# A change to a kernel

A Trainium2 kernel in Tile for eight cores. Each change is traced through the code before it is run; then its result is given, and at the end why.

## The inputs

From the reference program:

~~~python
D_MODEL = 1024
BATCH = 1
SEQ = 256
DEPTH = 1
HEAD_DIM = 64
SB_HEADS = 8
SB_WIDTH = SB_HEADS * HEAD_DIM
RWKV_HEADS = 8
RWKV_WIDTH = RWKV_HEADS * HEAD_DIM
DECAY_RANK = 64
ICLR_RANK = 64
GATE_RANK = 128
RWKV_COLS = 3 * RWKV_WIDTH + DECAY_RANK + ICLR_RANK + GATE_RANK
IN_COLS = 3 * SB_WIDTH + RWKV_COLS + 2 * D_MODEL
PLE_DIM = 256
N_EXPERTS = 32
TOP_K = 4
EXPERT_HIDDEN = D_MODEL
SWIGLU_LIMIT = 7.0
SWIGLU_ALPHA = 1.702
Q_BLOCK = 128
MOE_BLOCK = 256
RMS_EPS = 1e-5
GN_EPS = 64e-5
kernel_name = "hybrid_stickbreak_rwkv7_moe_block"
_drawn_inputs = setup_float32
def setup_float32(seed: int = 0) -> dict:
    key = jax.random.key(0)
    ks = jax.random.split(key, 32)
    L, D, E, F = DEPTH, D_MODEL, N_EXPERTS, EXPERT_HIDDEN
    nrm = lambda k, shape, s: jax.random.normal(k, shape, jnp.float32) * s
    return {
        "x": nrm(ks[0], (BATCH, SEQ, D), 1.0),
        "p": nrm(ks[1], (L, BATCH, SEQ, PLE_DIM), 1.0),
        "mix_norm_g": 1.0 + nrm(ks[2], (L, D), 0.02),
        "w_in": nrm(ks[3], (L, D, IN_COLS), D ** -0.5),
        "rwkv_mu": jax.random.uniform(ks[4], (L, RWKV_COLS), jnp.float32),
        "rwkv_w0": jax.random.uniform(ks[5], (L, RWKV_WIDTH), jnp.float32, -4.0, 1.0),
        "rwkv_w_up": nrm(ks[6], (L, DECAY_RANK, RWKV_WIDTH), 0.5 * DECAY_RANK ** -0.5),
        "rwkv_a0": nrm(ks[7], (L, RWKV_WIDTH), 0.1),
        "rwkv_a_up": nrm(ks[8], (L, ICLR_RANK, RWKV_WIDTH), ICLR_RANK ** -0.5),
        "rwkv_g_up": nrm(ks[9], (L, GATE_RANK, RWKV_WIDTH), GATE_RANK ** -0.5),
        "rwkv_k_k": 0.85 + nrm(ks[10], (L, RWKV_WIDTH), 0.05),
        "rwkv_k_a": 1.0 + nrm(ks[11], (L, RWKV_WIDTH), 0.05),
        "rwkv_r_k": nrm(ks[12], (L, RWKV_HEADS, HEAD_DIM), 0.1),
        "rwkv_lnx_w": 1.0 + nrm(ks[13], (L, RWKV_WIDTH), 0.02),
        "rwkv_lnx_b": nrm(ks[14], (L, RWKV_WIDTH), 0.01),
        "w_out_a": nrm(ks[15], (L, SB_WIDTH, D), SB_WIDTH ** -0.5),
        "w_out_b": nrm(ks[16], (L, RWKV_WIDTH, D), RWKV_WIDTH ** -0.5),
        "w_out": nrm(ks[17], (L, D, D), D ** -0.5),
        "ffn_norm_g": 1.0 + nrm(ks[18], (L, D), 0.02),
        "router_w": nrm(ks[19], (L, D, E), D ** -0.5),
        "router_b": nrm(ks[20], (L, E), 0.01),
        "exp_w1": nrm(ks[21], (L, E, D, 2 * F), D ** -0.5),
        "exp_b1": nrm(ks[22], (L, E, 2 * F), 0.01),
        "exp_w2": nrm(ks[23], (L, E, F, D), F ** -0.5),
        "exp_b2": nrm(ks[24], (L, E, D), 0.01),
        "ple_norm_g": 1.0 + nrm(ks[25], (L, D), 0.02),
        "ple_gate_w": nrm(ks[26], (L, D, D), D ** -0.5),
        "ple_proj_w": nrm(ks[27], (L, PLE_DIM, D), PLE_DIM ** -0.5),
        "final_norm_g": 1.0 + nrm(ks[28], (D,), 0.02),
    }
def setup_float32(seed=0):
    import zlib
    import numpy as np
    out = dict(_drawn_inputs(seed))
    spreads = {}
    factors = {'rwkv_lnx_w': 2.733,
     'rwkv_lnx_b': 8.764,
     'exp_b1': 8.0,
     'exp_b2': 8.0,
     'ple_norm_g': 47.72,
     'final_norm_g': 7.513}
    for name, (base, spread) in spreads.items():
        noise = np.random.default_rng([zlib.crc32(name.encode()), seed]).standard_normal(out[name].shape)
        drawn = base * np.exp(spread * noise) if base else spread * noise
        out[name] = __import__('jax').numpy.asarray(drawn.astype(out[name].dtype))
    for name, factor in factors.items():
        out[name] = (out[name] * factor).astype(out[name].dtype)
    return out
def setup_inputs():
    return {k: jnp.asarray(v).astype(jnp.bfloat16) for k, v in setup_float32(0).items()}
~~~

## The kernel

This version passes the check below. Parts that the changes do not touch are left out, as marked.

~~~python
import numpy as np
import ml_dtypes
import concourse.bass as bass
from concourse import mybir
bf16 = mybir.dt.bfloat16
f32 = mybir.dt.float32
f32r = mybir.dt.float32r
AF = mybir.ActivationFunctionType
OP = mybir.AluOpType
AX = mybir.AxisListType
ALL = ("core_a", "core_b", "hbm")
GROUPS = [list(range(8))]
LNEXP = "natural_log_exp_and_others"
SIGM = "sigmoid_and_others"
CAP = 64
HALF = float(np.exp(-0.5))
# ... lines 17 to 39 left out
def _const_table():
# ... lines 41 to 44 left out
    def add(name, a):
        CONST_COLS[name] = (sum(q.shape[1] for q in parts), a.shape[1])
        parts.append(a.astype(np.float32))
    add("id", np.eye(128))
    add("ones", np.ones((128, 128)))
    add("c64", np.concatenate([(P < Q) & same(64), (P <= Q) & same(64)], 1))
    add("strictU", P < Q)
    add("negtri", -1.0 * (P >= Q))
    add("ul16", np.concatenate([(P < Q) & same(16), (P > Q) & same(16)], 1))
    add("ul32", np.concatenate([(P < Q) & same(32) & ~same(16), (P > Q) & same(32) & ~same(16)], 1))
    add("l64", (P > Q) & same(64) & ~same(32))
    add("qsel", (P % 32) == (Q % 32))
    add("iota", np.broadcast_to(np.arange(64)[None, :], (128, 64)))
# ... lines 58 to 61 left out
def build(tc, ins, outs, dbg=None):
    nc = tc.nc
    V, S, G, T, SP = nc.vector, nc.scalar, nc.gpsimd, nc.tensor, nc.sync
    F = lambda ap: ap.bitcast(f32)
    out = outs[0]
    def show(name, ap):
        if dbg is not None:
            dbg(name, ap)
    S.preload_act_table_set("exp_and_others")
    pid_sp = SP.partition_id()
    pid_v = V.partition_id()
# ... lines 73 to 87 stand in the diff
        xt = [cst.tile([128, 1024], bf16, name=f"xt{i}") for i in range(2)]
        NC1 = CONST_COLS["c64"][0]
        ct = cst.tile([128, CONSTS.shape[1]], bf16, name="ct")
        ctd = nc.inline_tensor(CONSTS, name="consttab")
        SP.dma_start(out=xt[0][:], in_=x_ap[0, 0:128, :])
        S.dma_start(out=ct[:, 0:NC1], in_=ctd[:, 0:NC1])
        SP.dma_start(out=xt[1][:], in_=x_ap[0, 128:256, :])
        row = lambda ap, c=128: ap.rearrange("(r c) -> r c", c=c)
        Rg = cst.tile([8, 128], bf16, name="Rg")
        S.dma_start(out=Rg[:], in_=row(ins["mix_norm_g"][0]))
        def C(name):
            a, n = CONST_COLS[name]
            return ct[:, a : a + n]
        ident = C("id")
        R = cst.tile([32, 128], bf16, name="R")
        G.memset(R[:], 0.0)
        w_in = ins["w_in"]
        W = pa.tile([128, 8, 896], bf16, name="W")
        def wload(dst, src_off, n, dyn=True):
            col = bass.ds(pid_sp * n + src_off, n) if dyn else slice(src_off, src_off + n)
            SP.dma_start(
                out=W[:, :, dst : dst + n],
                in_=w_in[0, :, col].rearrange("(k p) c -> p k c", p=128),
# ... lines 111 to 118 left out
        G.dma_start(out=R[11:13, :], in_=mu[:, 1536:1792].rearrange("o (r c) -> (o r) c", c=128))
        G.dma_start(out=R[13:14, 0:64], in_=ins["rwkv_w0"][:, :])
        G.dma_start(out=R[14:15, 0:64], in_=ins["rwkv_a0"][:, :])
        G.dma_start(out=R[15:16, 0:64], in_=ins["rwkv_k_k"][:, :])
        G.dma_start(out=R[16:17, 0:64], in_=ins["rwkv_k_a"][:, :])
        G.dma_start(out=R[17:18, 0:64], in_=ins["rwkv_r_k"][0])
        waw = pa.tile([128, 64], bf16, name="waw")
        SP.dma_start(out=waw[0:64, :], in_=ins["rwkv_w_up"][0])
        SP.dma_start(out=waw[64:128, :], in_=ins["rwkv_a_up"][0])
# ... lines 128 to 134 left out
        gup = cst.tile([128, 64], bf16, name="gup")
        lnw = cst.tile([128, 2, 64], bf16, name="lnw")
# ... lines 137 to 145 left out
        def late_loads():
            G.dma_start(out=gup[:], in_=ins["rwkv_g_up"][0])
            G.dma_start(out=lnw[:, 0, :], in_=ins["rwkv_lnx_w"][:, :].to_broadcast([128, 64]))
            G.dma_start(out=lnw[:, 1, :], in_=ins["rwkv_lnx_b"][:, :].to_broadcast([128, 64]))
            G.dma_start(out=R2[0:8, :], in_=row(ins["ffn_norm_g"][0]))
            G.dma_start(out=R2[8:16, :], in_=row(ins["ple_norm_g"][0]))
            G.dma_start(out=Wab[0:64], in_=ins["w_out_a"][0].rearrange("(h d) c -> d h c", d=64))
            G.dma_start(out=Wab[64:128], in_=ins["w_out_b"][0].rearrange("(h d) c -> d h c", d=64))
            G.dma_start(out=Wo[:], in_=ins["w_out"][0].rearrange("(r p) c -> p r c", p=128))
            G.dma_start(out=rw[:], in_=ins["router_w"][0])
            G.dma_start(out=rb[:], in_=ins["router_b"][:, :].to_broadcast([128, 32]))
            G.dma_start(out=b1r[:], in_=ins["exp_b1"][0].rearrange("e (f c) -> (e f) c", c=256))
            G.dma_start(out=b2r[:], in_=ins["exp_b2"][0])
            G.dma_start(out=prow[:], in_=ins["p"][0, 0])
            for q in range(4):
                G.dma_start(
                    out=fg[q * 32 : q * 32 + 32, :],
                    in_=ins["final_norm_g"][q * 256 : q * 256 + 256].unsqueeze(0).to_broadcast([32, 256]),
# ... lines 164 to 169 left out
        def load_job(job, pool, slot):
# ... lines 171 to 183 left out
            src = {"w2": ins["exp_w2"][0, e], "ple": ins["ple_gate_w"][0], "prj": ins["ple_proj_w"][0]}[kind]
            for j in range(2):
                r0 = (2 * f + j) * 128
                for h in range(2):
                    SP.dma_start(
                        out=t[:, j, h * 512 : h * 512 + 512], in_=src[r0 : r0 + 128, h * 512 : h * 512 + 512]
# ... lines 190 to 192 left out
            elif kind == "ple":
                plew.append(t)
            else:
                wt2["prj"] = t
        for j_, job in enumerate(jobs[:NA]):
            load_job(job, wpA, j_)
        st.enter_context(tc.manual_schedule(engines={mybir.EngineType.Activation}))
        stP = ExitStack()
        stP.enter_context(tc.manual_schedule(engines={mybir.EngineType.PE}))
        stV = ExitStack()
        stV.enter_context(tc.manual_schedule(engines={mybir.EngineType.DVE}))
        sl = [slice(0, 128), slice(128, 256)]
        z2 = [pa.tile([128, 257], f32, name=f"zz{j}") for j in range(4)]
        eps = cst.tile([128, 2], f32, name="eps")
        c12 = cst.tile([128, 2], f32, name="c12")
        zi = cst.tile([128, 384], bf16, name="zi")
        reset = pa.tile([64, 256], f32, name="reset")
        Pt = cst.tile([64, 4, 65], f32, name="Pt")
        V.memset(eps[:], -0.5)
# ... lines 212 to 217 left out
        V.memset(Pt[:, :, 0:1], 1.0)
        V.memset(c12[:, 0:1], 0.5)
        V.memset(c12[:, 1:2], 64e-5)
        onesr = cst.tile([128, 128], f32r, name="onesr")
        identf = cst.tile([128, 128], f32, name="identf")
        idr = cst.tile([128, 128], f32r, name="idr")
        qsr = cst.tile([128, 128], f32r, name="qsr")
        hi = pa.tile([128, 8, 256], bf16, name="hi")
        hf32 = [pa.tile([128, 2, 256], f32r, name=f"hf{j}", tag="TT", bufs=4) for j in range(4)]
        Wr = pa.tile([128, 8, 320], f32r, name="Wr")
        ssx = pa.tile([128, 2], f32, name="ssx")
        msx = pa.tile([128, 2], f32, name="msx")
        rstd = cst.tile([128, 2], f32, name="rstd")
# ... lines 231 to 241 stand in the diff
                    k = b * 2 + kk_
                    T.transpose(
                        tp[:, kk_ * 256 + i * 128 : kk_ * 256 + i * 128 + 128], xt[i][:, k * 128 : k * 128 + 128], ident
                    )
        S.activation(junk[0][:], xt[0][:], AF.Square, accum_out=ssx[:, 0:1])
        V.tensor_copy(identf[:], ident)
        V.tensor_copy(onesr[:], C("ones"))
        V.tensor_copy(zi[:, 128:256], ident)
        V.tensor_copy(mixg[:], cpg[:, 0:8])
        V.scalar_tensor_tensor(
            junk[1][:], xt[1][:], 1.0, xt[1][:], op0=OP.mult, op1=OP.mult, accum_out=ssx[:, 1:2]
        )
        V.tensor_scalar(msx[:], ssx[:], 1.0 / 1024, 1e-5, op0=OP.mult, op1=OP.add)
        G.tensor_tensor(rstd[:], msx[:], eps[:], op=OP.pow)
# ... lines 256 to 261 stand in the diff
        cols = cst.tile([128, 48], f32, name="cols")
        col = lambda j, n=128: cols[0:n, j : j + 1]
# ... lines 264 to 274 stand in the diff
            V.tensor_scalar(dg[:, i, :], identf[:], rstd[:, i : i + 1], None, op0=OP.mult)
        V.tensor_copy(Wr[:, :, 0:64], W[:, :, 0:64])
        V.tensor_copy(Wr[:, :, 64:128], W[:, :, 64:128])
        o3, o1 = ps(), ps()
        for k in range(8):
            pm_(o3, 192, 128, k, hf32, k, 8)
            if k == 3:
                for i in range(2):
                    mm(rps[:, sl[i]], onesr[:], dg[:, i, :])
        T.transpose(cp[:, 0:32], R[:], ident[0:32, 0:32])
        for k in range(8):
            pm_(o1, 0, 128, k, hf32, k, 8)
        V.tensor_copy(rbc[:], rps[:, 0:256])
        low(0)
        V.tensor_copy(cols[:, 0:32], cp[:, 0:32])
        V.tensor_scalar(om[:], cols[:, 9:18], -1.0, 1.0, op0=OP.mult, op1=OP.add)
        V.tensor_scalar(hc_[:], cols[:, 9:18], 0.5, None, op0=OP.mult)
        def z_of(o, n, j):
            V.tensor_tensor(z2[j][0:n, 1:257], o[0:n, 0:256], rbc[0:n, :], op=OP.mult)
            return z2[j]
        def t_of(z, n, c, j):
            t = pa.tile([128, 256], f32, name=f"t{j}")
            S.activation(t[0:n, :], z[0:n, 1:257], AF.Copy, scale=om[0:n, c - 9 : c - 8])
            return t
        def blend(dst, z, t, c, a, b):
            V.scalar_tensor_tensor(
                dst, z[a:b, 0:256], cols[a:b, c : c + 1], t[a:b, :], op0=OP.mult, op1=OP.add
            )
        f64 = lambda name, dt=f32: pa.tile([64, 256], dt, name=name)
        x3r = pa.tile([128, 256], f32r, name="x3r")
        m3, rT, kT, vT, sgw, aT, L = (f64(n) for n in ("m3", "rT", "kT", "vT", "sgw", "aT", "L"))
        kkr, u, Pi, kh, tb, k2 = (f64(n) for n in ("kkr", "u", "Pi", "kh", "tb", "k2"))
        kq, bt, kt, rk = (f64(n, f32r) for n in ("kq", "bt", "kt", "rk"))
        AR = pa.tile([64, 2, 256], f32r, name="AR")
        ns = pa.tile([128, 2], f32, name="ns")
        nr = pa.tile([128, 2], f32, name="nr")
        dgn = pa.tile([128, 2, 128], f32r, name="dgn")
        ch = lambda ap: ap.rearrange("p (c t) -> p c t", c=4)
        vsb = pa.tile([128, 2, 64], bf16, name="vsb")
        qk = pa.tile([64, 2, 256], bf16, name="qk")
        sgx = pa.tile([128, 256], f32r, name="sgx")
        gab = cst.tile([128, 2, 256], bf16, name="gab")
        tg = cst.tile([128, 2, 256], f32, name="tg")
        sp = pa.tile([128, 3, 128], f32, name="sp")
        sp2 = sp[:].rearrange("p a b -> p (a b)")
        spr = pa.tile([128, 3, 128], f32r, name="spr")
# ... lines 321 to 349 stand in the diff
            for _ in range(n):
                next(wk, None)
        zw = z_of(o3, 128, 2)
        V.tensor_scalar(om2[:], hc_[:, 7:8], -1.0, 1.0, op0=OP.mult, op1=OP.add)
        low(1)
# ... lines 355 to 412 stand in the diff
            mm(pAN[i][:, 128:256], AR[:, 0, sl[i]], bt[:, sl[i]])
            mm(pAN[i][:, 0:128], bt[:, sl[i]], AR[:, 0, sl[i]])
        for i in range(2):
            mm(pAr[i], bt[:, sl[i]], AR[:, 1, sl[i]])
        v3 = [p[:, 0:256].rearrange("p (j t) -> p j t", j=2) for p in pAN]
        m2 = lambda n: C(n).rearrange("p (j t) -> p j t", j=2)
# ... lines 419 to 424 stand in the diff
            mm(p[:, 0:128], NN[i][:, 1, :], NN[i][:, 0, :])
# ... lines 426 to 481 stand in the diff
            p = ps()
# ... lines 483 to 506 stand in the diff
        X = []
        for i in range(2):
# ... lines 509 to 521 stand in the diff
        fill(3)
        Tt = []
        for i in range(2):
            p = ps()
# ... lines 526 to 578 stand in the diff
            mm(o, MT[:, c - 1, :], st_[c][:])
            sn = pa.tile([64, 64], f32r, name=f"st{c+1}")
# ... lines 581 to 586 stand in the diff
                        pr[0:64, 0:256].rearrange("p (i t) -> p i t", i=2)[:, :, c_ * 64 : c_ * 64 + 64],
# ... lines 588 to 593 stand in the diff
        pay1 = cst.tile([128, 256], bf16, name="pay1")
        bst = pa.tile([128, 2, 6], f32, name="bst")
        bag = pa.tile([128, 2, 2], f32, name="bag")
        yv = pa.tile([128, 2, 64], f32, name="yv")
        gr = pa.tile([128, 2], f32, name="gr")
        mm(py[:, 0:64], RW[:, 0, 1, :], st_[1][:], start=False)
        o = py[:, 64:128]
        mm(o, AKT[:, 1, 128:256], TM[:, 1, 2, :], stop=False)
# ... lines 602 to 616 stand in the diff
        S.activation(gr[:], bag[:, :, 1], AF.Ln, bias=c12[:, 1:2])
        S.activation(gr[:], gr[:], AF.Exp, scale=-0.5)
        V.tensor_tensor(spr[:].rearrange("p a b -> p (a b)"), sp2, pz[:, 0:384], op=OP.max)
        for b in (0, 2):
            V.tensor_tensor(spr[:, b, :], F(spr[:, b, :]), C("strictU"), op=OP.mult)
        pc = ps()
        for b, (j, i) in enumerate(blks):
            o = pc[:, b * 128 : b * 128 + 128]
            mm(o, qk[:, 1, sl[j]], qk[:, 0, sl[i]], stop=False)
# ... lines 626 to 637 stand in the diff
            )
# ... lines 639 to 652 stand in the diff
            V.scalar_tensor_tensor(att[:, b, :], att[:, b, :], 1.0, C("strictU"), op0=OP.min, op1=OP.mult)
        pyt = ps()
        for i in range(2):
            T.transpose(pyt[0:64, sl[i]], yv[:, i, :], identf[:])
        po = ps()
        mm(po[0:64, 0:128], vsb[:, 0, :], att[:, 0, :])
        mm(po[0:64, 128:256], vsb[:, 0, :], att[:, 1, :], stop=False)
        mm(po[0:64, 128:256], vsb[:, 1, :], att[:, 2, :], start=False)
# ... lines 661 to 668 stand in the diff
        cp2 = ps(1024, bf16)
        T.transpose(cp2[:, 0:16], R2[:], ident[0:16, 0:16])
        V.tensor_copy(cols[:, 32:48], cp2[:, 0:16])
        stA.close()
        wpB = st.enter_context(tc.sbuf_pool(name="wpB", bufs=1, reuse_waits="tile"))
        for j_, job in enumerate(jobs[NA:], NA):
            slot = j_ % (NA + NB)
            load_job(job, wpA if slot < NA else wpB, slot)
        prj = wt2["prj"]
        stB = ExitStack()
        pbp = stB.enter_context(tc.sbuf_pool(name="pb", bufs=1))
# ... lines 680 to 683 left out
        def gather(dst, src):
            with tc.collective(replica_groups=GROUPS, shared_outs=[dst[:]], sems=1) as cc:
                (recv,) = cc.sems
                inc = cc.remote_dma_broadcast_einops(dst[:], src[:], remote_sem=recv, repeat="R p f -> S p R f")
                cc.wait_inc(recv, inc, acquire=[dst[:]])
# ... lines 689 to 698 left out
        V.tensor_tensor(pay2[:], mga[:], mgb[:], op=OP.add)
# ... lines 700 to 706 left out
        for i in range(2):
            for r in range(8):
                mm(px2[:, i * 128 : i * 128 + 128], all2[:, r, i * 128 : i * 128 + 128], Wo[:, r, :], start=(r == 0), stop=(r == 7))
            V.tensor_tensor(x2t[:, i, :], px2[:, i * 128 : i * 128 + 128], xt[i][:, bass.ds(pid_v * 128, 128)], op=OP.add)
            S.activation(sq[:], x2t[:, i, :], AF.Square, accum_out=p3f[:, i : i + 1])
        V.tensor_copy(pay3[:], fl(x2t[:]))
        pxt = ps()
        for i in range(2):
            T.transpose(pxt[:, i * 128 : i * 128 + 128], x2t[:, i, :], identf[:])
        x2T = pbp.tile([128, 256], f32r, name="x2T")
        S.activation(x2T[:], pxt[:, 0:256], AF.Copy)
        rwg = pbp.tile([128, 32], f32r, name="rwg")
        gown = pbp.tile([128, 1], f32, name="gown")
        V.tensor_copy(gown[:], cols[:, bass.ds(pid_v + 32, 1)])
# ... lines 721 to 732 left out
        V.tensor_reduce(red[:], all3r[:].rearrange("p r f -> p f r"), axis=AX.X, op=OP.add)
        rs2 = pbp.tile([128, 2], f32, name="rs2")
        V.tensor_scalar(rs2[:], red[:, 0:2], 1.0 / 1024, 1e-5, op0=OP.mult, op1=OP.add)
        rstd2 = cst.tile([128, 2], f32, name="rstd2")
        G.tensor_tensor(rstd2[:], rs2[:], eps[:], op=OP.pow)
        htok_ = cst.tile([128, 8, 256], bf16, name="htok", tag="bigB")
        htok = htok_[:].rearrange("p (i a) c -> p i (a c)", i=2)
        for i in range(2):
            S.activation(
                htok[:, i, :].rearrange("p (r c) -> p r c", r=8),
                all3[:, :, i * 128 : i * 128 + 128],
                AF.Copy,
                scale=rstd2[:, i : i + 1],
# ... lines 746 to 756 left out
        V.tensor_scalar(iom[:], C("iota"), -1000.0, None, op0=OP.add)
        for i in range(2):
            V.scalar_tensor_tensor(
                lg[:, i, :], red[:, 2 + 32 * i : 34 + 32 * i], rstd2[:, i : i + 1], rb[:], op0=OP.mult, op1=OP.add
# ... lines 761 to 765 left out
        mm(ppos[:, 0:4], C("strictU"), mo[:, 0, :])
        mm(ppos[:, 4:8], C("strictU"), mo[:, 1, :], stop=False)
        mm(ppos[:, 4:8], C("ones"), mo[:, 0, :], start=False)
        V.scalar_tensor_tensor(
            pos[:], mo[:], -1000.0, ppos[:, 0:8].rearrange("p (i e) -> p i e", i=2), op0=OP.mult, op1=OP.add
# ... lines 771 to 773 left out
        for i in range(2):
            V.tensor_tensor(
                Sel[:, i, :, :],
                iom[:].unsqueeze(1).to_broadcast([128, 4, 64]),
                pos[:, i, :].unsqueeze(2).to_broadcast([128, 4, 64]),
# ... lines 779 to 781 left out
        for k2_ in range(4):
# ... lines 783 to 793 left out
            for kk_ in range(2):
                k = k2_ * 2 + kk_
                if k2_ % 2:
                    S.activation(xs[:, k, :], pgx[:, kk_ * 256 : kk_ * 256 + 256], AF.Copy, scale=cols[:, 32 + k : 33 + k])
                else:
                    V.tensor_scalar(xs[:, k, :], pgx[:, kk_ * 256 : kk_ * 256 + 256], cols[:, 32 + k : 33 + k], None, op0=OP.mult)
        V.tensor_scalar(ntop[:], top[:, :, 0], -1.0, None, op0=OP.mult)
        for i in range(2):
            S.activation(ex[:, i, :], lg[:, i, :], AF.Exp, bias=ntop[:, i : i + 1])
# ... lines 803 to 805 left out
        S.preload_act_table_set(SIGM)
        V.reciprocal(gsum[:], gsum[:])
        V.tensor_tensor(
            go[:], ex[:, :, bass.ds(pid_v * 4, 4)], gsum[:].unsqueeze(2).to_broadcast([128, 2, 4]), op=OP.mult
        )
        for i in range(2):
            V.tensor_tensor(
                SelG[:, i, :, :], Sel[:, i, :, :], go[:, i, :].unsqueeze(2).to_broadcast([128, 4, 64]), op=OP.mult
# ... lines 814 to 816 left out
        for pr_ in range(2):
            for i in range(2):
                T.transpose(
                    psg[:, pr_ * 256 + i * 128 : pr_ * 256 + i * 128 + 128],
                    SelG[:, i, 2 * pr_ : 2 * pr_ + 2, :].rearrange("p e c -> p (e c)"),
                    ident,
# ... lines 823 to 834 left out
        for j in range(2):
            T.transpose(ppt[:, j * 32 : j * 32 + 32], prow[:, j * 128 : j * 128 + 128], ident[0:32, 0:32])
        pT = cst.tile([128, 2, 32], bf16, name="pT")
        V.tensor_copy(pT[:].rearrange("p a b -> p (a b)"), ppt[:, 0:64])
        stB.close()
        stC = ExitStack()
        mp = stC.enter_context(tc.sbuf_pool(name="mp", bufs=2))
        ysb = []
        PEO = lambda: tc.manual_schedule(engines={mybir.EngineType.PE})
        stM = ExitStack()
        stM.enter_context(PEO())
        def expert_up(pr_, n):
            e0 = 2 * pr_
            pgu = ps()
            for hf_ in range(2):
                f = 2 * n + hf_
                for k in range(9):
                    for q in range(2):
# ... lines 853 to 856 left out
                        else:
                            ef = e * 8 + f
                            l, r = ident[0:32, ef : ef + 1].to_broadcast([32, 64]), b1r[:]
                        mm(o, l, r, start=(k == 0), stop=(k == 8), tile_position=(0, q * 64))
            gu = pgu[:].rearrange("p (c two) -> p two c", two=2)
# ... lines 862 to 864 left out
            S.activation(sg_[:], gm[:], AF.Sigmoid, scale=1.702)
            uc = mp.tile([128, 256], f32, name=f"uc{pr_}{n}", tag="uc")
            V.tensor_scalar(uc[:], gu[:, 1, :], 7.0, -7.0, op0=OP.min, op1=OP.max)
            V.scalar_tensor_tensor(uc[:], uc[:], 1.0, gm[:], op0=OP.add, op1=OP.mult)
            act = mp.tile([128, 256], bf16, name=f"act{pr_}{n}", tag="act", bufs=3)
            V.tensor_tensor(act[:], uc[:], sg_[:], op=OP.mult)
            return act
        def flip(actT, n, act):
            pt = ps(1024, bf16)
            for h in range(2):
                T.transpose(pt[:, h * 128 : h * 128 + 128], act[:, h * 128 : h * 128 + 128], ident)
            S.activation(actT[:, 2 * n : 2 * n + 2, :].rearrange("p a b -> p (a b)"), pt[:, 0:256], AF.Copy)
        def expert_down(pr_, yps, actT, f):
            for h in range(2):
                for q in range(2):
# ... lines 880 to 884 left out
                    else:
                        l, r = ident[0:4, e : e + 1].to_broadcast([4, 64]), b2r[:, hc]
                    mm(yps[h][hb, :], l, r, start=(f == 8), stop=(f == 7), tile_position=(0, q * 64))
        def finish_pair(j):
# ... lines 889 to 892 left out
            for c4 in range(4):
                src = yps[c4 // 2][:, (c4 % 2) * 256 : (c4 % 2) * 256 + 256]
                dst = y[:, c4 * 256 : c4 * 256 + 256]
                if c4 < 2:
                    V.tensor_copy(dst, src)
                else:
                    S.activation(dst, src, AF.Copy)
            ysb.append(y)
# ... lines 901 to 912 left out
        part = mp.tile([128, 8, 8, 32], bf16, name="part", tag="part", bufs=1)
        for d2 in (0, 2, 1, 3):
            pcmb = ps()
            for dd in range(2):
                d = d2 * 2 + dd
                for pr_ in range(2):
                    mm(
                        pcmb[:, dd * 256 : dd * 256 + 256],
# ... lines 921 to 925 left out
            dst = part[:, :, d2 * 2 : d2 * 2 + 2, :].rearrange("p s d t -> p d s t")
            src = pcmb[:].rearrange("p (d s t) -> p d s t", d=2, s=8)
            if d2 % 2:
                S.activation(dst, src, AF.Copy)
            else:
                V.tensor_copy(dst, src)
        rec = mp.tile([128, 8, 256], bf16, name="rec", tag="rec", bufs=1)
# ... lines 933 to 953 left out
        S.activation(pps[:], ppp[:, 0:256], AF.Copy)
        gple = cols[:, 40:48].unsqueeze(2).to_broadcast([128, 8, 32])
        d8 = lambda ap: ap.rearrange("p (d t) -> p d t", d=8)
        hp = [mp.tile([128, 8, 32], bf16, name=f"hp{j}", tag=f"hp{j}", bufs=1) for j in range(2)]
# ... lines 958 to 972 left out
        for r in range(8):
            mm(px3[:, 0:256], ident, rec[:, r, :], start=(r == 0), stop=(r == 7))
        x3 = mp.tile([128, 256], f32, name="x3", tag="sg")
        V.tensor_tensor(x3[:], px3[:, 0:256], x2o[:], op=OP.add)
        V.tensor_tensor(hp[1][:], d8(px3[:, 0:256]), gple, op=OP.mult)
        x3q = mp.tile([128, 256], bf16, name="x3q", tag="act", bufs=3)
        S.activation(x3q[:], x3[:], AF.Square)
        x3h = mp.tile([128, 256], bf16, name="x3h", tag="act", bufs=3)
# ... lines 981 to 1030 left out
~~~

## The check

Each version is built for the chip and then run in the instruction-level simulator with its race detector on. The run must end, and the outputs must be finite and agree with the reference within bounds. A version can fail by a data race, a semaphore race, a deadlock, NaN or inf, wrong values, a read of memory that it has not written, or a refusal by the build. The simulator fills memory that was never written with NaN and refuses most reads of bytes that still belong to an earlier tile. Tile gives a tile its slot at its first write; tiles of one tag take their slots in the order in which the code first writes them, while other ready work may be reordered; a deadlock over slots is found when the kernel is built. The race detector takes semaphore waits and drains, with what follows from them, as order. Queue order serves between TensorE's matmuls and transposes, except in the row-tile case below; on another engine it does not order a compute instruction's write after an earlier compute instruction's read, whatever the distance. It also counts as data races, when nothing orders them, two engines on one PSUM bank and 32-partition quadrant, reads included; two matmuls from different row tiles of one tiling mode into one bank and quadrant; and two Pool instructions in which different Q7 cores both read or both write the same 16 partitions, the cores being counted from each operand's start partition. A wait on an engine's compute instruction covers its earlier compute instructions. Most reads of SBUF or PSUM bytes last written under another tensor's name are refused, padding included.

## Change 1, to the kernel above

~~~diff
--- before.py
+++ after.py
@@ -73,15 +73,22 @@
     from contextlib import ExitStack
     with ExitStack() as st:
         cst = st.enter_context(tc.sbuf_pool(name="cst", bufs=1))
-        pp = st.enter_context(tc.psum_pool(name="pp", bufs=8))
+        ppc = st.enter_context(tc.psum_pool(name="ppc", bufs=1))
+        stQ = ExitStack()
+        pool_ps = [stQ.enter_context(tc.psum_pool(name="ppa", bufs=3))]
         NA, NB = 16, 17
         wpA = st.enter_context(tc.sbuf_pool(name="wpA", bufs=1))
         stA = ExitStack()
         pa = stA.enter_context(tc.sbuf_pool(name="pa", bufs=1))
         cnt = [0]
-        def ps(n=512, dt=f32):
+        def ps(n=512, dt=f32, tag=None):
             cnt[0] += 1
-            return pp.tile([128, n], dt, name=f"ps{cnt[0]}", tag="ps")
+            name = f"ps{cnt[0]}"
+            if tag == "hC":
+                return ppc.tile([128, n], dt, name=name, tag=tag)
+            if tag:
+                return pool_ps[0].tile([128, n], dt, name=name, tag=tag, bufs=1)
+            return pool_ps[0].tile([128, n], dt, name=name, tag="ps")
         def mm(o, l, r, start=True, stop=True, **kw):
             return T.matmul(o, l, r, start=start, stop=stop, **kw)
         x_ap = ins["x"]
@@ -231,11 +238,11 @@
         mixg = cst.tile([128, 8], f32, name="mixg")
         dg = pa.tile([128, 2, 128], f32r, name="dg")
         junk = [pa.tile([128, 1024], bf16, name="junk0", tag="AKT"), pa.tile([128, 1024], bf16, name="junk1", tag="RW")]
-        cpg = ps(1024, bf16)
+        cpg = ps(1024, bf16, "hC")
         T.transpose(cpg[:, 0:8], Rg[:], ident[0:8, 0:8])
         tps = []
         for b in range(4):
-            tp = ps(1024, bf16)
+            tp = ps(1024, bf16, ("hA", "hB", "hN0", "hN1")[b])
             tps.append(tp)
             for i in range(2):
                 for kk_ in range(2):
@@ -256,6 +263,8 @@
         tsrc = lambda k: tps[k // 2][:, (k % 2) * 256 : (k % 2) * 256 + 256]
         for k in range(8):
             S.activation(hf32[k // 2][:, k % 2, :], tsrc(k), AF.Copy, scale=mixg[:, k : k + 1])
+        for k in range(2, 8):
+            S.activation(hi[:, k, :], tsrc(k), AF.Copy, scale=mixg[:, k : k + 1])
         def low(k):
             V.tensor_scalar(hi[:, k, :], tsrc(k), mixg[:, k : k + 1], None, op0=OP.mult)
         waD = pa.tile([128, 64], f32r, name="waD")
@@ -264,11 +273,11 @@
         om = cst.tile([128, 9], f32, name="om")
         hc_ = cst.tile([128, 9], f32, name="hc")
         om2 = cst.tile([128, 1], f32, name="om2")
-        rbc = pa.tile([128, 256], f32, name="rbc")
+        rbc = cst.tile([128, 256], f32, name="rbc")
         pm_ = lambda o, c0, n, k, src, j, tot: mm(
             o[0:n, 0:256], (Wr if src is hf32 else W)[:, k, c0 : c0 + n], src[k // 2][:, k % 2, :] if src is hf32 else src[:, k, :], start=(j == 0), stop=(j == tot - 1)
         )
-        cp = ps(1024, bf16)
+        cp = ps(1024, bf16, "hC")
         rps = ps()
         V.tensor_copy(Wr[:, :, 192:320], W[:, :, 192:320])
         for i in range(2):
@@ -321,29 +330,30 @@
         blks = ((0, 0), (0, 1), (1, 1))
         oo = {}
         def work():
-            oo["g"] = ps()
+            A = ps(tag="hA")
+            oo["g"], oo["q"] = A[:, 0:256], A[:, 256:512]
             for k in range(8):
                 pm_(oo["g"], 320, 128, k, hi, k, 8)
                 yield
-            oo["r"] = ps()
+            B = ps(tag="hB")
+            oo["r"], oo["v"] = B[:, 0:256], B[:, 256:384]
             for k in range(8):
                 pm_(oo["r"], 128, 64, k, hf32, k, 8)
                 yield
-            oo["q"] = ps()
-            for k in range(8):
-                pm_(oo["q"], 448, 128, k, hi, k, 8)
-                yield
-            oo["v"] = ps()
             for i in range(2):
                 for k in range(8):
                     o = oo["v"][:, i * 64 : i * 64 + 64]
                     mm(o, hi[:, k, sl[i]], W[:, k, 576:640], start=(k == 0), stop=(k == 7))
                     if k % 2:
                         yield
+            for k in range(8):
+                pm_(oo["q"], 448, 128, k, hi, k, 8)
+                yield
+            D = ps(tag="hC")
+            oo["gates"] = D
             for j in range(2):
-                oo[j] = ps()
                 for k in range(8):
-                    pm_(oo[j], 640 + 128 * j, 128, k, hi, k, 8)
+                    pm_(D[:, j * 256 : j * 256 + 256], 640 + 128 * j, 128, k, hi, k, 8)
                     yield
         wk = work()
         def fill(n):
@@ -355,58 +365,66 @@
         tw = t_of(zw, 128, 11, 2)
         blend(m3[:], zw, tw, 11, 0, 64)
         S.activation(x3r[0:64, :], m3[:], AF.Tanh)
+        V.tensor_copy(waD[:], waw[:])
         blend(x3r[64:128, :], zw, tw, 11, 64, 128)
-        V.tensor_copy(waD[:], waw[:])
-        low(2)
-        low(3)
-        for k in range(4, 8):
-            S.activation(hi[:, k, :], tsrc(k), AF.Copy, scale=mixg[:, k : k + 1])
+        fill(3)
         pw_, pa_ = ps(), ps()
         mm(pw_[0:64, 0:256], waD[0:64, :], x3r[0:64, :])
         mm(pa_[0:64, 0:256], waD[64:128, :], x3r[64:128, :])
+        fill(5)
         z1 = z_of(o1, 128, 0)
         t1 = t_of(z1, 128, 9, 0)
         S.activation(sgw[:], pw_[0:64, 0:256], AF.Tanh, scale=0.5, bias=hc_[0:64, 4:5])
         V.tensor_copy(Wr[:, :, 128:192], W[:, :, 128:192])
         blend(kT[:], z1, t1, 9, 64, 128)
-        fill(8)
         S.activation(kq[:], kT[:], AF.Square, scale=col(15, 64))
         V.tensor_scalar(sgw[:], sgw[:], 1.0, None, op0=OP.add)
         V.tensor_tensor_scan(L[:], reset[:], sgw[:], 0.0, op0=OP.mult, op1=OP.add)
         S.activation(aT[:], pa_[0:64, 0:256], AF.Tanh, scale=0.5, bias=hc_[0:64, 5:6])
+        fill(4)
         pn = ps()
         for i in range(2):
             mm(pn[:, i * 2 : i * 2 + 2], kq[:, sl[i]], onesr[0:64, 0:2])
         V.tensor_scalar(ns[:], pn[:, 0:4:2], 1e-24, None, op0=OP.max)
-        pow_n = G.tensor_tensor(nr[:], ns[:], eps[:], op=OP.pow)
+        blend(rT[:], z1, t1, 9, 0, 64)
+        G.tensor_tensor(nr[:], ns[:], eps[:], op=OP.pow)
         ntr = pa.tile([128, 128], f32r, name="ntr")
         non = pa.tile([128, 128], f32r, name="non")
         rkc = pa.tile([64, 2], f32r, name="rkc")
         RW = pa.tile([64, 2, 2, 128], f32r, name="RW", tag="RW")
+        S.activation(kkr[:], kT[:], AF.Copy, scale=col(15, 64))
+        S.activation(Pt[:, :, 1:65], ch(L[:]), AF.Exp, scale=-0.5 * HALF)
+        S.activation(u[:], aT[:], AF.Identity, scale=hc_[0:64, 7:8], bias=om2[0:64, :])
+        S.activation(Pi[:], L[:], AF.Exp, scale=0.5 * HALF)
+        G.tensor_tensor(k2[:], u[:], kT[:], op=OP.mult)
+        G.tensor_tensor(kt[:], k2[:], Pi[:], op=OP.mult)
+        pow_n = G.tensor_tensor(rk[:], rT[:], k2[:], op=OP.mult)
         with tc.issue_after(getattr(pow_n, "ins", pow_n)):
             late_loads()
-        S.activation(kkr[:], kT[:], AF.Copy, scale=col(15, 64))
-        S.activation(Pt[:, :, 1:65], ch(L[:]), AF.Exp, scale=-0.5 * HALF)
-        S.activation(Pi[:], L[:], AF.Exp, scale=0.5 * HALF)
-        S.activation(u[:], aT[:], AF.Identity, scale=hc_[0:64, 7:8], bias=om2[0:64, :])
-        fill(8)
+        fill(4)
         V.scalar_tensor_tensor(tb[:], aT[:], 1.0, kkr[:], op0=OP.add, op1=OP.mult)
+        V.scalar_tensor_tensor(ch(kh[:]), ch(kkr[:]), -1.0, Pt[:, :, 0:64], op0=OP.mult, op1=OP.mult)
+        V.scalar_tensor_tensor(tb[:], tb[:], 0.5, Pi[:], op0=OP.mult, op1=OP.mult)
+        V.tensor_copy(idr[:], ident)
+        fill(12)
         pnb = ps()
         for i in range(2):
             V.tensor_scalar(dgn[:, i, :], identf[:], nr[:, i : i + 1], None, op0=OP.mult)
             mm(pnb[0:64, sl[i]], onesr[:, 0:64], dgn[:, i, :])
-        fill(8)
-        V.scalar_tensor_tensor(ch(kh[:]), ch(kkr[:]), -1.0, Pt[:, :, 0:64], op0=OP.mult, op1=OP.mult)
-        V.scalar_tensor_tensor(tb[:], tb[:], 0.5, Pi[:], op0=OP.mult, op1=OP.mult)
+        fill(3)
         V.tensor_tensor(AR[:, 0, :], kh[:], pnb[0:64, 0:256], op=OP.mult)
         V.tensor_tensor(bt[:], tb[:], pnb[0:64, 0:256], op=OP.mult)
-        blend(rT[:], z1, t1, 9, 0, 64)
         V.tensor_tensor(ch(AR[:, 1, :]), ch(rT[:]), Pt[:, :, 1:65], op=OP.mult)
         fl = lambda ap: ap.rearrange("p i t -> p (i t)")
         two = lambda ap, n=128: ap.unsqueeze(1).to_broadcast([128, 2, n])
         def mat(name, i, n=2, tag=None):
             return pa.tile([128, n, 128], f32r, name=f"{name}_{i}", tag=tag or f"{name}_{i}", bufs=4 if tag else 1)
-        pAN = [ps(), ps()]
+        def evac(i, dst, src):
+            if i == 0:
+                V.tensor_copy(dst, src)
+            else:
+                S.activation(dst, src, AF.Copy)
+        pAN = [ps(tag="hN0"), ps(tag="hN1")]
         NN, QR, UL, L64, ArbT = [], [], [], [], []
         pAr = [p[:, 256:384] for p in pAN]
         for i in range(2):
@@ -419,6 +437,8 @@
         for i in range(2):
             NN.append(mat("NN0", i))
             V.tensor_tensor(NN[i][:], v3[i], m2("ul16"), op=OP.mult)
+        for i in range(2):
+            S.activation(vsb[:, i, :], oo["v"][:, i * 64 : i * 64 + 64], AF.Copy, scale=rstd[:, i : i + 1])
         TT = [mat("T1", i, 4, "TT") for i in range(2)]
         for i in range(2):
             p = ps()
@@ -426,56 +446,47 @@
             mm(p[:, 128:256], NN[i][:, 0, :], NN[i][:, 1, :])
             S.activation(TT[i][:, 0:3:2, :], p[:, 0:256].rearrange("p (j t) -> p j t", j=2), AF.Copy)
             V.tensor_tensor(TT[i][:, 1:4:2, :], F(NN[i][:]), two(identf[:]), op=OP.add)
-        V.tensor_tensor(k2[:], u[:], kT[:], op=OP.mult)
-        V.tensor_tensor(kt[:], k2[:], Pi[:], op=OP.mult)
         fill(3)
-        late = []
-        def zv_path():
-            zv = z_of(oo["r"], 64, 1)
-            yield
-            tv = t_of(zv, 64, 10, 1)
-            blend(vT[:], zv, tv, 10, 0, 64)
-            V.tensor_tensor(rk[:], rT[:], k2[:], op=OP.mult)
-            yield
-        zvp = zv_path()
+        zv = z_of(oo["r"], 64, 1)
         m4 = pa.tile([128, 256], f32, name="m4")
         AKT = pa.tile([128, 2, 256], f32r, name="AKT", tag="AKT")
+        tv = t_of(zv, 64, 10, 1)
         for lev in (2, 3):
             nT = [mat(f"T{lev}", i, 4, "TT") for i in range(2)]
-            pl = [ps(), ps()]
             for i in range(2):
-                mm(pl[i][:, 0:256], TT[i][:, 2, :], fl(TT[i][:, 0:2, :]))
-                mm(pl[i][:, 256:512], TT[i][:, 0, :], fl(TT[i][:, 2:4, :]))
-            for i in range(2):
-                pv = pl[i][:].rearrange("p (j t) -> p j t", j=4)
-                S.activation(nT[i][:, 0:3:2, :], pv[:, 0:3:2, :], AF.Copy)
-                V.tensor_tensor(nT[i][:, 1:4:2, :], pv[:, 1:4:2, :], F(TT[i][:, 1:4:2, :]), op=OP.add)
+                pl = ps()
+                for j in (0, 2):
+                    c0 = j * 128
+                    mm(pl[:, c0 : c0 + 256], TT[i][:, 2 - j, :], fl(TT[i][:, j : j + 2, :]), stop=False)
+                    mm(pl[:, c0 + 128 : c0 + 256], idr[:], TT[i][:, j + 1, :], start=False)
+                evac(i, fl(nT[i][:]), pl[:])
             TT = nT
-            next(zvp)
             if lev == 2:
-                pK = ps()
+                blend(vT[:], zv, tv, 10, 0, 64)
+                pK = ps(tag="hB")
                 for i in range(2):
                     mm(pK[:, i * 256 : i * 256 + 256], kt[:, sl[i]], AR[:, :, sl[i]])
                 pK3 = pK[:].rearrange("p (i t) -> p i t", i=2)
                 fill(1)
             else:
-                fill(3)
+                for i in range(2):
+                    UL.append(mat("UL32", i))
+                    V.tensor_tensor(UL[i][:], v3[i], m2("ul32"), op=OP.mult)
+                fill(2)
         for i in range(2):
             p = ps()
-            mm(p[:, 0:128], TT[i][:, 2, :], TT[i][:, 1, :])
-            mm(p[:, 128:256], TT[i][:, 0, :], TT[i][:, 3, :])
             QR.append(mat("QR0", i, 2, "QR"))
-            UL.append(mat("UL32", i))
-            V.tensor_tensor(UL[i][:], v3[i], m2("ul32"), op=OP.mult)
-            V.tensor_tensor(QR[i][:], p[:, 0:256].rearrange("p (j t) -> p j t", j=2), F(TT[i][:, 1:4:2, :]), op=OP.add)
+            for j in range(2):
+                o = p[:, j * 128 : j * 128 + 128]
+                mm(o, TT[i][:, 2 - 2 * j, :], TT[i][:, 1 + 2 * j, :], stop=(i == 0))
+                if i:
+                    mm(o, idr[:], TT[i][:, 1 + 2 * j, :], start=False)
+            if i:
+                S.activation(fl(QR[i][:]), p[:, 0:256], AF.Copy)
+            else:
+                V.tensor_tensor(QR[i][:], p[:, 0:256].rearrange("p (j t) -> p j t", j=2), F(TT[i][:, 1:4:2, :]), op=OP.add)
         XT = pa.tile([128, 2, 128], f32r, name="XT")
         TM = pa.tile([128, 2, 3, 64], f32r, name="TM")
-        tq = [ps(), ps()]
-        for i in range(2):
-            for j, src in enumerate((F(bt[:, sl[i]]), F(kt[:, sl[i]]), vT[:, sl[i]])):
-                T.transpose(tq[0][:, i * 192 + j * 64 : i * 192 + j * 64 + 64], src, identf[0:64, 0:64])
-            T.transpose(tq[1][:, i * 64 : i * 64 + 64], F(AR[:, 0, sl[i]]), identf[0:64, 0:64])
-        S.activation(TM[:].rearrange("p i a b -> p (i a b)"), tq[0][:, 0:384], AF.Copy)
         V.tensor_tensor(AKT[:], pK3, two(C("c64"), 256), op=OP.mult)
         X = []
         for i in range(2):
@@ -483,24 +494,33 @@
             mm(p[:, 0:128], UL[i][:, 1, :], QR[i][:, 0, :])
             mm(p[:, 128:256], UL[i][:, 0, :], QR[i][:, 1, :])
             X.append(mat("X32", i))
-            S.activation(fl(X[i][:]), p[:, 0:256], AF.Copy)
-        S.activation(XT[:, :, 0:64], tq[1][:, 0:128].rearrange("p (i t) -> p i t", i=2), AF.Copy)
+            evac(i, fl(X[i][:]), p[:, 0:256])
         z4 = z_of(oo["g"], 128, 3)
-        t4 = t_of(z4, 128, 12, 3)
-        fill(3)
+        tq = ps()
+        for i in range(2):
+            for j, src in enumerate((F(bt[:, sl[i]]), F(kt[:, sl[i]]), vT[:, sl[i]])):
+                T.transpose(tq[:, i * 192 + j * 64 : i * 192 + j * 64 + 64], src, identf[0:64, 0:64])
+            T.transpose(tq[:, 384 + i * 64 : 384 + i * 64 + 64], F(AR[:, 0, sl[i]]), identf[0:64, 0:64])
+        S.activation(TM[:].rearrange("p i a b -> p (i a b)"), tq[:, 0:384], AF.Copy)
+        S.activation(XT[:, :, 0:64], tq[:, 384:512].rearrange("p (i t) -> p i t", i=2), AF.Copy)
         Q2 = []
         for i in range(2):
             p = ps()
-            mm(p[:, 0:128], QR[i][:, 1, :], X[i][:, 0, :])
-            mm(p[:, 128:256], QR[i][:, 0, :], X[i][:, 1, :])
             Q2.append(mat("QR1", i, 2, "QR"))
-            V.tensor_tensor(fl(Q2[i][:]), p[:, 0:256], F(fl(QR[i][:])), op=OP.add)
+            for j in range(2):
+                o = p[:, j * 128 : j * 128 + 128]
+                mm(o, QR[i][:, 1 - j, :], X[i][:, j, :], stop=(i == 0))
+                if i:
+                    mm(o, idr[:], QR[i][:, j, :], start=False)
+            if i:
+                S.activation(fl(Q2[i][:]), p[:, 0:256], AF.Copy)
+            else:
+                V.tensor_tensor(fl(Q2[i][:]), p[:, 0:256], F(fl(QR[i][:])), op=OP.add)
             L64.append(mat("L64", i, 1))
             V.tensor_tensor(L64[i][:, 0, :], pAN[i][:, 128:256], C("l64"), op=OP.mult)
         QR = Q2
-        blend(m4[:], z4, t4, 12, 0, 128)
-        S.activation(m4[:], m4[:], AF.Tanh, scale=0.5)
-        pg_ = ps()
+        t4 = t_of(z4, 128, 12, 3)
+        pg_ = ps(tag="hB")
         for i in range(2):
             mm(pg_[:, i * 64 : i * 64 + 64], AKT[:, i, 0:128], TM[:, i, 2, :])
         fill(3)
@@ -509,13 +529,10 @@
             p = ps()
             mm(p[:, 0:128], L64[i][:, 0, :], QR[i][:, 0, :])
             X.append(mat("X64", i, 1))
-            if i:
-                S.activation(X[i][:, 0, :], p[:, 0:128], AF.Copy)
-            else:
-                V.tensor_copy(X[i][:, 0, :], p[:, 0:128])
+            evac(i, X[i][:, 0, :], p[:, 0:128])
+        blend(m4[:], z4, t4, 12, 0, 128)
         S.activation(XT[:, :, 64:128], pg_[:, 0:128].rearrange("p (i t) -> p i t", i=2), AF.Copy)
-        o = oo["q"]
-        V.scalar_tensor_tensor(qk[:, 0, :], o[0:64, 0:256], 0.125, rbc[0:64, :], op0=OP.mult, op1=OP.mult)
+        S.activation(m4[:], m4[:], AF.Tanh, scale=0.5)
         for i in range(2):
             ArbT.append(mat("ArbT", i, 1))
             V.tensor_tensor(ArbT[i][:, 0, :], pAr[i], C("c64")[:, 128:256], op=OP.mult)
@@ -526,53 +543,52 @@
             mm(p[:, 0:128], QR[i][:, 1, :], X[i][:, 0, :])
             Tt.append(mat("Tt", i, 1))
             V.tensor_tensor(Tt[i][:, 0, :], p[:, 0:128], F(QR[i][:, 0, :]), op=OP.add)
-        V.tensor_tensor(qk[:, 1, :], o[64:128, 0:256], rbc[64:128, :], op=OP.mult)
-        fill(100)
+        S.activation(sgx[:], m4[:], AF.Identity, scale=0.5, bias=c12[:, 0:1])
+        S.preload_act_table_set(LNEXP)
+        o = oo["q"]
+        V.scalar_tensor_tensor(qk[:, 0, :], o[0:64, :], 0.125, rbc[0:64, :], op0=OP.mult, op1=OP.mult)
+        V.tensor_tensor(qk[:, 1, :], o[64:128, :], rbc[64:128, :], op=OP.mult)
+        fill(3)
         WG = []
         for i in range(2):
             p = ps()
             mm(p[:, 0:128], Tt[i][:, 0, :], XT[:, i, :])
             WG.append(mat("WG", i, 1))
-            if i:
-                S.activation(WG[i][:, 0, :], p[:, 0:128], AF.Copy)
-            else:
-                V.tensor_copy(WG[i][:, 0, :], p[:, 0:128])
+            V.tensor_copy(WG[i][:, 0, :], p[:, 0:128])
         wg = lambda i, a, b, h=slice(0, 128): WG[i][h, 0, a:b]
-        for j in range(2):
-            V.tensor_tensor(tg[:, j, :], oo[j][:, 0:256], rbc[:], op=OP.mult)
-        S.activation(sgx[:], m4[:], AF.Identity, scale=0.5, bias=c12[:, 0:1])
-        S.activation(tg[:].rearrange("p a b -> p (a b)"), tg[:].rearrange("p a b -> p (a b)"), AF.Tanh, scale=0.5)
-        S.preload_act_table_set(LNEXP)
-        pz = ps()
+        pz = ps(tag="hA")
         for b, (j, i) in enumerate(blks):
             mm(pz[:, b * 128 : b * 128 + 128], qk[:, 1, sl[j]], qk[:, 0, sl[i]])
-        pr = ps()
+        gupr = pa.tile([128, 64], f32r, name="gupr")
+        V.tensor_copy(gupr[:], gup[:])
+        V.tensor_copy(rkc[:], cols[0:64, 17:18].to_broadcast([64, 2]))
+        fill(100)
         MT = pa.tile([64, 2, 64], f32r, name="MT")
         hf = [slice(0, 64), slice(64, 128)]
-        pre = []
+        pre, pms = [], [None, None]
         for c in range(3):
             h = hf[c % 2]
             pst = ps()
             o = pst[0:64, 0:64]
+            mm(o, TM[h, c // 2, 1, :], TM[h, c // 2, 2, :], stop=False)
+            mm(o, TM[h, c // 2, 0, :], wg(c // 2, 64, 128, h), start=False)
             if c in (1, 2):
                 pm = pst[0:64, 64:128]
                 mm(pm, wg(c // 2, 0, 64, h), TM[h, c // 2, 0, :])
-                V.tensor_tensor(MT[:, c - 1, :], pm, identf[0:64, 0:64], op=OP.add)
-            mm(o, TM[h, c // 2, 1, :], TM[h, c // 2, 2, :], stop=False)
-            mm(o, TM[h, c // 2, 0, :], wg(c // 2, 64, 128, h), start=False)
             pc_ = pa.tile([64, 64], f32r if c == 0 else f32, name=f"pre{c}")
             V.tensor_scalar(pc_[:], o, Pt[:, c, 64:65], None, op0=OP.mult)
+            if c in (1, 2):
+                V.tensor_tensor(MT[:, c - 1, :], pm, identf[0:64, 0:64], op=OP.add)
             pre.append(pc_)
         st_ = [None, pre[0]]
-        V.tensor_scalar(
-            RW[:].rearrange("p a b c -> p (a b c)"), C("c64")[0:64, 0:1].to_broadcast([64, 512]), 0.0, None, op0=OP.mult
-        )
+        pr = ps(tag="hB")
         for i in range(2):
             mm(pr[0:64, i * 128 : i * 128 + 128], wg(i, 0, 64), ArbT[i][:, 0, :])
         V.tensor_scalar(sp2, pz[:, 0:384], 40.0, None, op0=OP.min)
         S.activation(sp2, sp2, AF.Exp)
         S.activation(sp2, sp2, AF.Ln, bias=1.0)
-        py = ps()
+        py = ps(tag="hN0")
+        pgb = ps(tag="hN1")
         for c in (1, 2):
             pst = ps()
             o = pst[0:64, 0:64]
@@ -581,6 +597,13 @@
             V.scalar_tensor_tensor(sn[:], o, Pt[:, c, 64:65], pre[c][:], op0=OP.mult, op1=OP.add)
             st_.append(sn)
             if c == 1:
+                V.tensor_scalar(
+                    RW[:].rearrange("p a b c -> p (a b c)"),
+                    C("c64")[0:64, 0:1].to_broadcast([64, 512]),
+                    0.0,
+                    None,
+                    op0=OP.mult,
+                )
                 for c_ in range(2):
                     V.tensor_tensor(
                         RW[:, :, c_, c_ * 64 : c_ * 64 + 64],
@@ -588,6 +611,9 @@
                         F(AR[:, 1, :]).rearrange("p (i t) -> p i t", i=2)[:, :, c_ * 64 : c_ * 64 + 64],
                         op=OP.add,
                     )
+                for i in range(2):
+                    mm(pgb[:, i * 64 : i * 64 + 64], sgx[:, sl[i]], gupr[:])
+                    mm(pgb[:, 128 + i * 2 : 130 + i * 2], rk[:, sl[i]], rkc[:])
                 o = py[:, 0:64]
                 mm(o, AKT[:, 0, 128:256], TM[:, 0, 2, :], stop=False)
                 mm(o, ArbT[0][:, 0, :], wg(0, 64, 128), start=False, stop=False)
@@ -602,15 +628,14 @@
         mm(o, ArbT[1][:, 0, :], wg(1, 64, 128), start=False, stop=False)
         mm(o, RW[:, 1, 0, :], st_[2][:], start=False, stop=False)
         mm(o, RW[:, 1, 1, :], st_[3][:], start=False)
-        gupr = pa.tile([128, 64], f32r, name="gupr")
-        V.tensor_copy(gupr[:], gup[:])
-        V.tensor_copy(rkc[:], cols[0:64, 17:18].to_broadcast([64, 2]))
+        bon = pa.tile([128, 4], f32, name="bon")
+        V.tensor_copy(bon[:], pgb[:, 128:132])
+        pg3 = pgb[:, 0:128].rearrange("p (i t) -> p i t", i=2)
+        gl = pa.tile([128, 2, 64], f32, name="gl")
+        V.tensor_tensor(gl[:], pg3, two(lnw[:, 0, :], 64), op=OP.mult)
+        dd_ = pa.tile([128, 2, 64], f32, name="dd")
         V.tensor_copy(ntr[:], C("negtri"))
         V.tensor_scalar(non[:], C("ones"), -1.0, None, op0=OP.mult)
-        pgb = ps()
-        for i in range(2):
-            mm(pgb[:, i * 64 : i * 64 + 64], sgx[:, sl[i]], gupr[:])
-            mm(pgb[:, 128 + i * 2 : 130 + i * 2], rk[:, sl[i]], rkc[:])
         for i in range(2):
             V.bn_stats(bst[:, i, :], py[:, i * 64 : i * 64 + 64])
             V.bn_aggr(bag[:, i, :], bst[:, i, :])
@@ -626,12 +651,10 @@
             mm(o, ntr[:], spr[:, b, :], start=False, stop=(b != 1))
             if b == 1:
                 mm(o, non[:], spr[:, 2, :], start=False)
-        bon = pa.tile([128, 4], f32, name="bon")
-        V.tensor_copy(bon[:], pgb[:, 128:132])
-        pg3 = pgb[:, 0:128].rearrange("p (i t) -> p i t", i=2)
-        gl = pa.tile([128, 2, 64], f32, name="gl")
-        V.tensor_tensor(gl[:], pg3, two(lnw[:, 0, :], 64), op=OP.mult)
-        dd_ = pa.tile([128, 2, 64], f32, name="dd")
+        for i in range(2):
+            V.scalar_tensor_tensor(
+                yv[:, i, :], py[:, i * 64 : i * 64 + 64], bag[:, i, 0:1], gl[:, i, :], op0=OP.subtract, op1=OP.mult
+            )
         for i in range(2):
             V.scalar_tensor_tensor(
                 dd_[:, i, :], F(TM[:, i, 2, :]), bon[:, 2 * i : 2 * i + 1], lnw[:, 1, :], op0=OP.mult, op1=OP.add
@@ -639,14 +662,8 @@
         V.tensor_tensor(dd_[:], dd_[:], pg3, op=OP.mult)
         for i in range(2):
             V.scalar_tensor_tensor(
-                yv[:, i, :], py[:, i * 64 : i * 64 + 64], bag[:, i, 0:1], gl[:, i, :], op0=OP.subtract, op1=OP.mult
-            )
-        for i in range(2):
-            V.scalar_tensor_tensor(
                 yv[:, i, :], yv[:, i, :], gr[:, i : i + 1], dd_[:, i, :], op0=OP.mult, op1=OP.add
             )
-        for i in range(2):
-            V.tensor_scalar(vsb[:, i, :], oo["v"][:, i * 64 : i * 64 + 64], rstd[:, i : i + 1], None, op0=OP.mult)
         att = pa.tile([128, 3, 128], bf16, name="att")
         S.activation(att[:].rearrange("p a b -> p (a b)"), pc[:, 0:384], AF.Exp)
         for b in (0, 2):
@@ -661,8 +678,14 @@
         S.activation(pay1[64:128, :], pyt[0:64, 0:256], AF.Copy)
         V.tensor_copy(pay1[0:64, :], po[0:64, 0:256])
         show("pay1", pay1[:])
+        stQ.close()
+        pool_ps[0] = st.enter_context(tc.psum_pool(name="ppb", bufs=7))
+        S.preload_act_table_set("exp_and_others")
+        for j in range(2):
+            V.tensor_tensor(tg[:, j, :], oo["gates"][:, j * 256 : j * 256 + 256], rbc[:], op=OP.mult)
+        tgf = tg[:].rearrange("p a b -> p (a b)")
+        S.activation(tgf, tgf, AF.Tanh, scale=0.5)
         S.activation(gab[:], tg[:], AF.Identity, scale=0.5, bias=c12[:, 0:1])
-        V.tensor_copy(idr[:], ident)
         V.tensor_copy(qsr[:], C("qsel"))
         stV.close()
         stP.close()
~~~

### Trace

1. Inventory, in diff order.
 - PSUM: `pp` (8 bufs) becomes `ppc` (tag hC) plus `ppa` (tag ps with 3, and hA, hB, hN0, hN1 with 1 each).
 - `cpg`, `cp` and later `D` go to hC; the four `tp` go to hA, hB, hN0, hN1.
 - `hi[:, 2..7]` is written early on ScalarE; `low(2)` and `low(3)` go.
 - `rbc` moves to `cst`.
 - `work()` packs g and q in A (hA), r and v in B (hB), both gates in D (hC).
 - Fill counts change; `k2`, `kt`, `rk` move to GpSimd; `late_loads` follows `rk`.
 - `idr` is written early; some adds become identity matmuls; `evac` splits copies.
 - `vsb`, `UL`, `tq`, `qk`, `gupr`, `rkc`, `RW` zeroing, `pgb`, `yv` and `dd_` move; `pz`, `pr`, `py` get held tags.
 - At the tail: `stQ.close()`, `ppb` with 7 bufs, then the gate tanh behind a new table preload.

2. Banks. `ppc` 1 + `ppa` 3 + 4 = 8 banks of 2 KiB. A [128,1024] bf16 tile and a [128,512] f32 tile are both 2 KiB. After `stQ.close()`, 1 + 7 = 8. It fits.

3. Do the fills produce each buffer before its read? Yields: g 1–8, r 9–16, v 17–24 (a yield every second k, 2×4), q 25–32, gates 33–48. The fills run 3, 8, 12, 16, 28, 31, then 34 after T1, 35, 37, 40, 43, and `fill(100)`. `vsb` reads v at 31 (needs 24). `zv` reads r at 34 (needs 16). `z4` reads g at 37. `qk` reads q at 40 (needs 32). The gates are read at the end. Every count suffices.

4. Inputs of the fills. Steps 1–3 read `hi` k = 0..2: `low(0)`, `low(1)` and the ScalarE loop `for k in range(2, 8)` all stand earlier. Step 9 needs `Wr[:, :, 128:192]`; that copy follows `z1`, after 8 steps and before the `fill(4)` that issues step 9. The move is sound.

5. Could a held tag deadlock, PE, ACT and DVE being in written order?
 - hA: tps[0] is read by two `hf32` copies, `low(0)`, `low(1)`, all before the first fill. A is read by `z4` and the two `qk` writes, before `pz`.
 - hB: tps[1] is read by ScalarE only, early. B is read by `vsb` and `zv`, both written before `pK`; `pK` by the `AKT` multiply before `pg_`; `pg_` by the `XT` copy before `pr`.
 - hN0/hN1: `pAN` is read by NN, UL, L64 and ArbT; `py` and `pgb` come after the ArbT loop.
 - hC: `mixg` reads `cpg` before `cp`; `cols[:, 0:32]` reads `cp` before step 33.
 Every release precedes the next first write on each queue, so no cycle forms.

6. The three ps slots. First writes: o3, rps (after k = 3), o1. Then `pw_` and `pa_` need two slots; `zw` frees o3's and `rbc` frees rps's, both earlier on DVE. `pn` needs o1's, freed by `z1`, which waits for nothing later. `pnb` needs one of `pw_`'s or `pa_`'s, freed by `sgw` or `aT`. In the level loops each `pl` is evacuated at once. X p0, X p1 and `tq` fill three; Q2 p0 reuses X p0's after `evac(0, ...)`. At the tail `pc`, `pyt` and `po` are three tiles, the earlier `pst` having been read by `sn`. Three suffice.

7. Packed banks and `first_mm`. The Trainium skill's PSUM page states that a `first_mm` matmul clears the bits, not data, over the bank and the quadrants written. In B, r ends at 16 before v starts at 17. In A, g ends before q. In D, j = 0 ends before j = 1. No open group is cleared. DVE or ACT reads against PE writes in one tile are dependencies that Tile serializes by bank.

8. Identity accumulation. Level, j = 0: cols 0:256 are TT[2]·TT[0:2] with start, then `idr` adds TT[1] on 128:256, whose bits are set. j = 2: c0 = 256, TT[0]·TT[2:4], then TT[3] on 384:512. Its start clears bits of the finished half only. `evac` copies all 512 columns, matching old `nT` slots 0, 2 (plain) and 1, 3 (added). Cols 0:128 never see a matmul of their own with `stop`; the same page says `last_mm` has no observable effect on hardware. QR0: j = 0 is TT[2]·TT[1], j = 1 is TT[0]·TT[3]; i = 0 adds on DVE, i = 1 through `idr`. QR1 uses QR[1-j]·X[j] plus QR[j]. Values match; `V.tensor_copy(idr[:], ident)` precedes every use.

9. GpSimd moves. `u`, `kT`, `k2`, `Pi`, `rT` are SBUF tiles `[64, 256]` from partition 0, so each Q7 core keeps its own 16 partitions; no PSUM operand. Is `rT` written first? `blend(rT[:], ...)` now stands before `rk`. `u` and `Pi` stand before `k2` and `kt`. Cross-engine waits come from Tile. An f32r output from GpSimd is a new form; the Trainium skill does not say it is forbidden, and the op is an SBUF elementwise multiply.

10. `gupr` on DVE now waits early for the `gup` DMA, which follows `rk` on GpSimd. `rk` needs only `rT` and `k2`, whose DVE and ACT producers precede `gupr`. That wait can be met.

11. Slots in SBUF. Tag TT has 4 slots: `hf32` is last read by step 16, before T1's write at 31; T3 takes T1's after level 2's matmuls. RW is zeroed in c == 1 before its adds and before its matmuls. `rbc` moves 1 KiB into `cst`; the total cannot be formed from the printed lines.

12. Tables. `m4` Tanh precedes `preload_act_table_set(LNEXP)`; `sp2`, `gr` and `att` use Exp and Ln after it. Gate Tanh follows the reload of `exp_and_others`, which holds tanh and exp, so the later `ex` is covered too. `yv` keeps its formula: `gl` now precedes it, and `dd_` is finished before the `gr` combine.

13. Tail. `oo["gates"]` lives in `ppc`, not closed by `stQ.close()`. `rbc` and `gates` are read before `stA.close()`. Later `ps()` calls find 7 slots; some later holders are in left-out lines and are not judged.

14. Weighing. No printed line gives a cycle, unordered access, unwritten read or changed value. The riskiest new accesses are the reuse of hB by `pK`, closed by `vsb` and `zv` standing before it, and the f32r outputs on GpSimd. The forecast is a pass, with residual doubt over space and builder rules.

Verdict before the run: it passes the check (chance of passing: 82 in 100).

### Result

The version passed the check.

## Why change 1 passed

A near version read memory that it had not written, or went out of bounds:

~~~text
concourse.bass_interp.WorkerFailure: Worker process crashed during simulation: 1 (exit code 1), 2 (exit code 1), 3 (exit code 1), 4 (exit code 1), 5 (exit code 1), 6 (exit code 1), 7 (exit code 1), 8 (exit code 1)
Worker 1 raised RuntimeError: Attempt to read data for sbuf tensor rT_369 (id: 74) accessed memory that's uninitialized
(The other workers' errors are in this exception's `raised`, and on stderr.)
~~~

From that version to this one:

~~~diff
--- before.py
+++ after.py
@@ -387,4 +387,5 @@
             mm(pn[:, i * 2 : i * 2 + 2], kq[:, sl[i]], onesr[0:64, 0:2])
         V.tensor_scalar(ns[:], pn[:, 0:4:2], 1e-24, None, op0=OP.max)
+        blend(rT[:], z1, t1, 9, 0, 64)
         G.tensor_tensor(nr[:], ns[:], eps[:], op=OP.pow)
         ntr = pa.tile([128, 128], f32r, name="ntr")
@@ -405,4 +406,5 @@
         V.scalar_tensor_tensor(ch(kh[:]), ch(kkr[:]), -1.0, Pt[:, :, 0:64], op0=OP.mult, op1=OP.mult)
         V.scalar_tensor_tensor(tb[:], tb[:], 0.5, Pi[:], op0=OP.mult, op1=OP.mult)
+        V.tensor_copy(idr[:], ident)
         fill(12)
         pnb = ps()
@@ -411,8 +413,6 @@
             mm(pnb[0:64, sl[i]], onesr[:, 0:64], dgn[:, i, :])
         fill(3)
-        V.tensor_copy(idr[:], ident)
         V.tensor_tensor(AR[:, 0, :], kh[:], pnb[0:64, 0:256], op=OP.mult)
         V.tensor_tensor(bt[:], tb[:], pnb[0:64, 0:256], op=OP.mult)
-        blend(rT[:], z1, t1, 9, 0, 64)
         V.tensor_tensor(ch(AR[:, 1, :]), ch(rT[:]), Pt[:, :, 1:65], op=OP.mult)
         fl = lambda ap: ap.rearrange("p i t -> p (i t)")
~~~

The riskiest point is the move of `rk` to GpSimd: `pow_n = G.tensor_tensor(rk[:], rT[:], k2[:], op=OP.mult)` now stands well before `AR[:, 1, :]` is formed. It is right only because `blend(rT[:], z1, t1, 9, 0, 64)` was moved up too, to just before the `nr` pow, so the write of `rT` comes first in code order and the Pool read waits for it.

The near version kept that blend after the `bt` multiply, below the `rk` line. Dependencies are traced in code order, so the later write could not feed the earlier read; it could only be ordered after it. Its message, "sbuf tensor rT_369 ... accessed memory that's uninitialized", names the tensor. It does not print the instruction, but `rk` is the only printed read of `rT` above the old blend.

The deciding rule comes from the code's order and the message: a read takes bytes from writers that stand before it. The moved `idr` copy does not bear on this.

In the kernel before the change, `rk` was computed on VectorE in `zv_path`, after the blend, which protected it. The `u`, `kT`, `k2` and `Pi` writers also stand before their Pool readers. A chip run is not run.

The trace in hindsight. The forecast was right. Step 9 decided it: "`blend(rT[:], ...)` now stands before `rk`", exactly the line the near version lacked. Step 3's yields and its counts of 31 at `vsb`, 34 at `zv` and 37 at `z4` recount correctly.

Step 3 is false in "`qk` reads q at 40" and in the end of its list: it leaves out one `fill(3)`. One stands after the `pg_` matmuls (40), one before `Tt = []` (43) and one after the `qk` writes (46), ahead of `fill(100)`. So `qk` stands at 43, still above the 32 it needs.

Step 8 is false in "Its start clears bits of the finished half only": by the PSUM page a `first_mm` matmul clears the bits of the whole 2 KiB bank, all 512 columns; columns 0:256 keep their data, and 256:512 are set by that matmul, so values hold.

Step 10 is false in "`rT` and `k2`, whose DVE and ACT producers": `k2` is written by `G.tensor_tensor`.

The result settles the doubts over SBUF space, left-out PSUM holders and f32r outputs from GpSimd, for build and simulator only.

To carry over. When an instruction is moved earlier or to another engine, list each operand and confirm that its writer still stands above it in the code; here `rT` needed its `blend` moved along with `rk`.
